# A change to a kernel

A Trainium2 kernel in Tile. Each change is traced through the code before it is run; then its result is given, and at the end why.

## The inputs

From the reference program:

~~~python
D_MODEL = 1024
BATCH = 1
SEQ = 1024
DEPTH = 1
GRID_W = 64
NA_HEADS = 8
NA_HEAD_DIM = 64
NA_WIN_ROWS_MAX = 8
NA_WIN_COLS = 16
DA_HEADS = 4
DA_HEAD_DIM = 64
NA_WIDTH = NA_HEADS * NA_HEAD_DIM
DA_WIDTH = DA_HEADS * 2 * DA_HEAD_DIM
MIX_WIDTH = NA_WIDTH + DA_WIDTH
IN_COLS = 3 * NA_WIDTH + 3 * DA_WIDTH
D_FF = -(-8 * D_MODEL // (3 * 256)) * 256
Q_BLOCK = 128
N_MOD = 6
RMS_EPS = 1e-6
kernel_name = "hybrid_na_diffattn_adaln_block"
_drawn_inputs = setup_inputs
def setup_inputs(seed: int = 0) -> dict:
    key = jax.random.key(seed)
    ks = jax.random.split(key, 20)
    f32 = jnp.float32
    L, D = DEPTH, D_MODEL
    def nrm(k, shape, scale):
        return jax.random.normal(k, shape, f32) * scale
    return {
        "x": nrm(ks[0], (BATCH, SEQ, D), 1.0),
        "c": nrm(ks[1], (BATCH, D), 1.0),
        "w_ada": nrm(ks[2], (L, D, N_MOD * D), 0.5 * D ** -0.5),
        "b_ada": nrm(ks[3], (L, N_MOD * D), 0.02),
        "g_mix": 1.0 + nrm(ks[4], (L, D), 0.02),
        "w_in": nrm(ks[5], (L, D, IN_COLS), D ** -0.5),
        "rpb": nrm(ks[6], (L, NA_HEADS, 2 * NA_WIN_ROWS_MAX - 1, 2 * NA_WIN_COLS - 1), 0.2),
        "lambda_q1": nrm(ks[7], (L, DA_HEAD_DIM), 0.1),
        "lambda_k1": nrm(ks[8], (L, DA_HEAD_DIM), 0.1),
        "lambda_q2": nrm(ks[9], (L, DA_HEAD_DIM), 0.1),
        "lambda_k2": nrm(ks[10], (L, DA_HEAD_DIM), 0.1),
        "subln_w": 1.0 + nrm(ks[11], (L, 2 * DA_HEAD_DIM), 0.02),
        "w_out": nrm(ks[12], (L, MIX_WIDTH, D), MIX_WIDTH ** -0.5),
        "g_ffn": 1.0 + nrm(ks[13], (L, D), 0.02),
        "w_gate_up": nrm(ks[14], (L, D, 2 * D_FF), D ** -0.5),
        "w_down": nrm(ks[15], (L, D_FF, D), D_FF ** -0.5),
        "g_final": 1.0 + nrm(ks[16], (D,), 0.02),
    }
def setup_inputs(seed=0):
    import zlib
    import numpy as np
    out = dict(_drawn_inputs(seed))
    spreads = {}
    factors = {'g_mix': 8.0,
     'rpb': 8.0,
     'lambda_q1': 64.0,
     'lambda_k1': 64.0,
     'lambda_q2': 23.481,
     'lambda_k2': 36.025,
     'subln_w': 26.623,
     'g_ffn': 8.0,
     'g_final': 8.187}
    for name, (base, spread) in spreads.items():
        noise = np.random.default_rng([zlib.crc32(name.encode()), seed]).standard_normal(out[name].shape)
        drawn = base * np.exp(spread * noise) if base else spread * noise
        out[name] = __import__('jax').numpy.asarray(drawn.astype(out[name].dtype))
    for name, factor in factors.items():
        out[name] = (out[name] * factor).astype(out[name].dtype)
    return out
~~~

## The kernel

This version passes the check below. Parts that the changes do not touch are left out, as marked.

~~~python
from contextlib import ExitStack
import ml_dtypes
import numpy as np
import concourse.bass as bass
import concourse.tile as tile
from concourse import mybir
from concourse._compat import with_exitstack
F32 = mybir.dt.float32
F32R = mybir.dt.float32r
BF16 = mybir.dt.bfloat16
F16 = mybir.dt.float16
AF = mybir.ActivationFunctionType
ALU = mybir.AluOpType
PSUM = bass.MemoryType.PSUM
DRAM = bass.MemoryType.DRAM
P = 128
D = 1024
S = 1024
NT = 8
KT = 8
DFF = 2816
NF = DFF // P
FG = 4
WB = 4
EPS = 1e-6
BIG = 1e30
FMAX = 3.4028234663852886e38
DOWN = 2.0 ** -40
LAMBDA_INIT = 0.8 - 0.6 * 1.0
SLOPES = [0.25, 0.0625, 0.015625, 0.00390625]
N_PAR = 65
def shape_constants():
    p = np.arange(P)
    pc, pr = p // 16, p % 16
    u, rk = np.arange(120), np.arange(16)
    dist = np.abs(64 * (pr[:, None, None] - rk[None, None, :]) + (pc[:, None, None] - (u[None, :, None] - 56)))
    dist = (SLOPES[0] * dist).reshape(P, 1920).astype(np.float16)
    def mask(i, j0, n):
        cq = 8 * i + pc
        ck = 8 * j0 + np.arange(n * 8)
        c0 = np.clip(cq - 8, 0, 48)
        r0 = np.clip(pr - 4, 0, 8)
        inc = (ck[None, :] >= c0[:, None]) & (ck[None, :] < c0[:, None] + 16)
        inr = (rk[None, :] >= r0[:, None]) & (rk[None, :] < r0[:, None] + 8)
        ok = inc[:, :, None] & inr[:, None, :]
        return np.where(ok, 0.0, BIG).reshape(P, n * P).astype(np.float32)
    masks = np.concatenate([mask(2, 1, 3), mask(0, 0, 2), mask(7, 6, 2)], axis=1).astype(ml_dtypes.bfloat16)
    eye = np.eye(P, dtype=np.float32)
    ident = np.concatenate([eye, eye[::-1]], axis=1)
    return {"dist": dist, "masks": masks, "ident": ident}
@with_exitstack
def block_kernel(ctx: ExitStack, tc: tile.TileContext, t: dict):
    nc = tc.nc
    V, A, G, PE, SY = nc.vector, nc.scalar, nc.gpsimd, nc.tensor, nc.sync
    x_v = t["x"].rearrange("(r c) d -> c r d", c=64)
# ... lines 56 to 61 left out
    cp = ctx.enter_context(tc.tile_pool(name="cp", bufs=1))
    gp = ctx.enter_context(tc.tile_pool(name="gp", bufs=1))
    sm = ctx.enter_context(tc.tile_pool(name="sm", bufs=1))
    ps = ctx.enter_context(tc.tile_pool(name="ps", bufs=1, space=PSUM))
    dr = ctx.enter_context(tc.tile_pool(name="dr", bufs=1, space=DRAM))
    def big(name):
        return ps.tile([P, 1024], F32, tag="big", bufs=3, name=name)
    def small(name):
        return ps.tile([P, 512], F32, tag="small", bufs=2, name=name)
    mx = ExitStack()
    mp = mx.enter_context(tc.tile_pool(name="mp", bufs=1))
    wp = mx.enter_context(tc.tile_pool(name="wp", bufs=WB))
    tp = ExitStack()
    dp = tp.enter_context(tc.tile_pool(name="dp", bufs=1))
    npool = tp.enter_context(tc.tile_pool(name="np", bufs=1))
    ident2 = cp.tile([P, 256], F32, name="ident2")
    SY.dma_start(out=ident2, in_=t["ident"])
    ident, anti = ident2[:, 0:128], ident2[:, 128:256]
    silc = cp.tile([P, KT], F32, name="silc")
    SY.dma_start(out=silc, in_=t["c"].rearrange("(p j) -> p j", j=KT))
    par = mp.tile([N_PAR, P], F32, tag="sq", bufs=4, name="par")
    SY.dma_start(out=par[0:8, :], in_=t["g_mix"].rearrange("(a b) -> a b", b=P))
    SY.dma_start(out=par[8:16, :], in_=t["g_ffn"].rearrange("(a b) -> a b", b=P))
    SY.dma_start(out=par[16:64, :], in_=t["b_ada"].rearrange("(a b) -> a b", b=P))
    SY.dma_start(out=par[64:65, :], in_=t["subln_w"].rearrange("(a b) -> a b", b=P))
    ones = cp.tile([P, P], F32, name="ones")
    G.memset(ones, 1.0)
    mean_e = cp.tile([P, 1], F32, name="mean_e")
    G.memset(mean_e, 1.0 / P)
    mhalf = cp.tile([P, 8], F32, name="mhalf")
    G.memset(mhalf, -0.5)
    A.activation(out=silc, in_=silc, func=AF.Silu)
    cols = cp.tile([P, N_PAR], F32, name="cols")
    pp = small("pp")
    PE.transpose(pp[:, 0:N_PAR], par, ident[0:N_PAR, 0:N_PAR])
    V.tensor_copy(out=cols, in_=pp[:, 0:N_PAR])
    cols1 = cp.tile([P, KT], F32, name="cols1")
    V.tensor_scalar(out=cols1, in0=cols[:, 24:32], scalar1=1.0, scalar2=None, op0=ALU.add)
    subw = cp.tile([P, 1], F32, name="subw")
    V.tensor_scalar(out=subw, in0=cols[:, 64:65], scalar1=1.0 - LAMBDA_INIT, scalar2=None, op0=ALU.mult)
    AB = cp.tile([P, 2, 2, KT], F32, name="AB")
    gcol = cp.tile([P, 2, KT], F32, name="gcol")
    def rstd_of(ssq, name):
        r = sm.tile([P, 2], F32, tag="rstd", bufs=6, name=name)
        G.tensor_scalar(out=r[:, 0:1], in0=ssq, scalar1=1.0 / D, scalar2=EPS, op0=ALU.mult, op1=ALU.add)
        G.tensor_tensor(out=r[:, 1:2], in0=r[:, 0:1], in1=mhalf[:, 0:1], op=ALU.pow)
        return r[:, 1:2]
    def split_w(raw, pool, name, **kw):
        kw = kw or {"tag": "w"}
        hi = pool.tile([P, 1024], F32R, name=f"{name}_h", **kw)
        lo = pool.tile([P, 1024], F32R, name=f"{name}_l", **kw)
        A.activation(out=hi, in_=raw, func=AF.Copy)
        G.tensor_tensor(out=lo, in0=raw, in1=hi.bitcast(F32), op=ALU.subtract)
        return hi, lo
    def modcols(acc, c0, ncol, dst, b0, g0, name):
        pm = small(name)
        for n in range(ncol):
            PE.matmul(pm[:, n:n + 1], acc[:, n * P:(n + 1) * P], ones[:, 0:1], start=True, stop=True)
        dst = dst[:, c0:c0 + ncol]
        V.tensor_tensor(out=dst, in0=pm[:, 0:ncol], in1=cols[:, b0 + c0:b0 + c0 + ncol], op=ALU.add)
        if g0 is not None:
            V.scalar_tensor_tensor(out=dst, in0=dst, scalar=1.0, in1=cols[:, g0 + c0:g0 + c0 + ncol],
                                   op0=ALU.add, op1=ALU.mult)
    MOD_DST = {2: (gcol[:, 0, :], None), 3: (AB[:, 1, 1, :], None), 4: (AB[:, 1, 0, :], 8), 5: (gcol[:, 1, :], None)}
    def bcast_cols(dst, src, pool, tag, nb, name):
        for n in range(2):
            dg = pool.tile([P, 512], F32, tag=tag, bufs=nb, name=f"{name}d{n}")
            pm = small(f"{name}b{n}")
            for e in range(4):
                V.tensor_scalar(out=dg[:, e * P:(e + 1) * P], in0=ident, scalar1=src[:, 4 * n + e:4 * n + e + 1],
                                scalar2=None, op0=ALU.mult)
                PE.matmul(pm[:, e * P:(e + 1) * P], ones, dg[:, e * P:(e + 1) * P], start=True, stop=True)
            A.activation(out=dst[:, n * 512:(n + 1) * 512], in_=pm, func=AF.Copy)
    o_dram = [dr.tile([P, S], F32, name=f"o_dram{c}") for c in range(8)]
    lamv = mp.tile([P, 4, 64], F32, tag="sq", bufs=4, name="lamv")
    for n, nm in enumerate(["lambda_q1", "lambda_k1", "lambda_q2", "lambda_k2"]):
        src = t[nm]
        SY.dma_start(out=lamv[:, n, :], in_=bass.AP(tensor=src.tensor, offset=src.offset, ap=[[0, P], [1, 64]]))
    lprod = mp.tile([P, 64], F32, tag="sq", bufs=4, name="lprod")
    lam = cp.tile([P, 4], F32, name="lam")
    for n in range(2):
        V.tensor_tensor_reduce(out=lprod, in0=lamv[:, 2 * n, :], in1=lamv[:, 2 * n + 1, :], scale=1.0, scalar=0.0,
                               op0=ALU.mult, op1=ALU.add, accum_out=lam[:, n:n + 1])
    A.activation(out=lam[:, 0:2], in_=lam[:, 0:2], func=AF.Exp)
    V.tensor_tensor(out=lam[:, 2:3], in0=lam[:, 1:2], in1=lam[:, 0:1], op=ALU.subtract)
    V.tensor_scalar(out=lam[:, 3:4], in0=lam[:, 2:3], scalar1=-LAMBDA_INIT, scalar2=None, op0=ALU.add)
    neglam = lam[:, 3:4]
    xT = [mp.tile([P, S], F32, tag="qk", bufs=10, name=f"xT{k}") for k in range(KT)]
    for i in range(NT):
        xt = mp.tile([P, D], F32, tag="p", bufs=4, name=f"x{i}")
        SY.dma_start(out=xt, in_=x_v[8 * i:8 * i + 8])
        junk = mp.tile([P, D], BF16, tag="sq", bufs=4, name=f"junk{i}")
        ssq = sm.tile([P, 1], F32, tag="ssq", bufs=4, name=f"ssq{i}")
        A.activation(out=junk, in_=xt, func=AF.Square, accum_out=ssq)
        r = rstd_of(ssq, f"rs{i}")
        V.tensor_scalar(out=xt, in0=xt, scalar1=r, scalar2=None, op0=ALU.mult)
        pt = big(f"xtp{i}")
        for k in range(KT):
            PE.transpose(pt[:, k * P:(k + 1) * P], xt[:, k * P:(k + 1) * P], ident)
        for k in range(KT):
            src, dst = pt[:, k * P:(k + 1) * P], xT[k][:, i * P:(i + 1) * P]
            if k % 2:
                V.tensor_copy(out=dst, in_=src)
            else:
                A.activation(out=dst, in_=src, func=AF.Copy)
    QB, KB, VB = 1536, 2048, 2560
    plan = [("c", QB), ("c", KB), ("c", QB + P), ("h", VB), ("h", VB), ("c", KB + P)]
    plan += [("c", QB + 2 * P), ("c", KB + 2 * P), ("h", VB + 256), ("h", VB + 256), ("c", QB + 3 * P), ("c", KB + 3 * P)]
    plan += [("c", 0), ("c", 512), ("h", 1024), ("h", 1024), ("c", P), ("c", 512 + P), ("c", 2 * P), ("c", 512 + 2 * P)]
    plan += [("h", 1280), ("h", 1280), ("c", 3 * P), ("c", 512 + 3 * P)]
    loaded = []
    def load_next(pool=None, **kw):
        n = len(loaded)
        if n >= len(plan):
            return
        kind, c0 = plan[n]
        raw = mp.tile([P, 1024], F32, tag="raw", bufs=2, name=f"w{n}_r")
        if kind == "c":
            SY.dma_start(out=raw.rearrange("p (k n) -> p k n", k=KT), in_=win_v[:, :, c0:c0 + P])
        else:
            kh = 1 if plan[n - 1] == plan[n] else 0
            SY.dma_start(out=raw.rearrange("p (k n) -> p k n", k=4), in_=win_v[:, 4 * kh:4 * kh + 4, c0:c0 + 256])
        loaded.append(split_w(raw, pool or wp, f"w{n}", **kw))
    used = [0]
    def next_w():
        while len(loaded) <= used[0]:
            load_next()
        used[0] += 1
        return loaded[used[0] - 1]
    wada_t = []
    for k in range(KT):
# ... lines 193 to 197 left out
        wt = src_pool.tile([P, KT, 256], F32, tag=tag, bufs=2 if k < 2 else 8, name=f"wada{k}")
        SY.dma_start(out=wt[:, :, 0:128], in_=wada_v[:, :, k * P:(k + 1) * P])
        SY.dma_start(out=wt[:, :, 128:256], in_=wada_v[:, :, D + k * P:D + (k + 1) * P])
        wada_t.append(wt)
    start_w = [next_w() for _ in range(3)]
    hh = [gp.tile([P, 2, S], F32R, tag="t8", bufs=8, name=f"hh{k}") for k in range(4)]
    hl = [gp.tile([P, 2, S], F32R, tag="t8", bufs=8, name=f"hl{k}") for k in range(4)]
    sps = [big(f"sps{n}") for n in range(3)]
    NDVE = 6
    for k in range(KT):
        acc = mp.tile([P, 256], F32, tag="sq", bufs=4, name=f"acc{k}")
        V.tensor_scalar(out=acc, in0=wada_t[k][:, 0, :], scalar1=silc[:, 0:1], scalar2=None, op0=ALU.mult)
# ... lines 210 to 213 left out
        for n in range(2):
            for j in range(NDVE, KT):
                PE.matmul(pm[:, n:n + 1], wada_t[k][:, j, n * P:(n + 1) * P], silc[:, j:j + 1],
                          start=(j == NDVE), stop=False)
            PE.matmul(pm[:, n:n + 1], acc[:, n * P:(n + 1) * P], ones[:, 0:1], start=False, stop=True)
        a_c, b_c = AB[:, 0, 0, k:k + 1], AB[:, 0, 1, k:k + 1]
        V.scalar_tensor_tensor(out=a_c, in0=pm[:, 1:2], scalar=cols1[:, k:k + 1], in1=cols[:, k:k + 1],
                               op0=ALU.add, op1=ALU.mult)
        V.tensor_tensor(out=b_c, in0=pm[:, 0:1], in1=cols[:, 16 + k:17 + k], op=ALU.add)
        xs = xT[k]
        hi, lo = hh[k // 2][:, k % 2, :], hl[k // 2][:, k % 2, :]
        A.activation(out=hi, in_=xs, func=AF.Identity, scale=a_c, bias=b_c)
        V.tensor_scalar(out=xs, in0=xs, scalar1=a_c, scalar2=b_c, op0=ALU.mult, op1=ALU.add)
        G.tensor_tensor(out=lo, in0=xs, in1=hi.bitcast(F32), op=ALU.subtract)
        for n in range(3):
            w_h, w_l = start_w[n]
            sl = slice(k * P, (k + 1) * P)
            for ti, (w, h) in enumerate([(w_h, hi), (w_l, hi), (w_h, lo)]):
                for hf in range(2):
                    PE.matmul(sps[n][:, hf * 512:(hf + 1) * 512], w[:, sl], h[:, hf * 512:(hf + 1) * 512],
                              start=(k == 0 and ti == 0), stop=(k == KT - 1 and ti == 2))
    def qk_t(name):
        return mp.tile([P, S], F32R, tag="qk", bufs=10, name=name)
    def evac_q(src, name):
        s0, s1 = qk_t(f"{name}_0"), qk_t(f"{name}_1")
        A.activation(out=s0[0:64, :], in_=src[0:64, :], func=AF.Copy, scale=-0.125)
        A.activation(out=s1[64:128, :], in_=src[64:128, :], func=AF.Copy, scale=-0.125)
        V.scalar_tensor_tensor(out=s0[64:128, :], in0=src[0:64, :], scalar=-0.125, in1=s0[0:64, :].bitcast(F32),
                               op0=ALU.mult, op1=ALU.subtract)
        V.scalar_tensor_tensor(out=s1[0:64, :], in0=src[64:128, :], scalar=-0.125, in1=s1[64:128, :].bitcast(F32),
                               op0=ALU.mult, op1=ALU.subtract)
        return s0, s1
    def evac_k(src, name):
        k0, k1, kl = qk_t(f"{name}_0"), qk_t(f"{name}_1"), qk_t(f"{name}_l")
        A.activation(out=k0[0:64, :], in_=src[0:64, :], func=AF.Copy)
        A.activation(out=k1[64:128, :], in_=src[64:128, :], func=AF.Copy)
        SY.dma_start(out=k0[64:128, :].bitcast(F32), in_=k0[0:64, :].bitcast(F32))
        SY.dma_start(out=k1[0:64, :].bitcast(F32), in_=k1[64:128, :].bitcast(F32))
        V.tensor_tensor(out=kl[0:64, :], in0=src[0:64, :], in1=k0[0:64, :].bitcast(F32), op=ALU.subtract)
        V.tensor_tensor(out=kl[64:128, :], in0=src[64:128, :], in1=k1[64:128, :].bitcast(F32), op=ALU.subtract)
        return k0, k1, kl
    qkv = {}
    def gen_qk(kind, key, name):
        w_h, w_l = next_w()
        load_next()
        out = big(name)
        for k in range(KT):
            sl = slice(k * P, (k + 1) * P)
            hi, lo = hh[k // 2][:, k % 2, :], hl[k // 2][:, k % 2, :]
            for ti, (w, h) in enumerate([(w_h, hi), (w_h, lo), (w_l, hi)]):
                for hf in range(2):
                    PE.matmul(out[:, hf * 512:(hf + 1) * 512], w[:, sl], h[:, hf * 512:(hf + 1) * 512],
                              start=(k == 0 and ti == 0), stop=(k == KT - 1 and ti == 2))
            yield 1.28
        qkv[key] = evac_q(out, name) if kind == "q" else evac_k(out, name)
    def gen_v(key, name, alloc, evac):
        ws = [next_w(), next_w()]
        load_next()
        vt = alloc()
        for half in range(2):
            out = big(f"{name}p{half}")
            for ii in range(4):
                i = half * 4 + ii
                for k in range(KT):
                    w_h, w_l = ws[k // 4]
                    sl = slice((k % 4) * 256, (k % 4 + 1) * 256)
                    hi = hh[k // 2][:, k % 2, i * P:(i + 1) * P]
                    lo = hl[k // 2][:, k % 2, i * P:(i + 1) * P]
                    for ti, (h, w) in enumerate([(hi, w_h), (lo, w_h), (hi, w_l)]):
                        PE.matmul(out[:, ii * 256:(ii + 1) * 256], h, w[:, sl],
                                  start=(k == 0 and ti == 0), stop=(k == KT - 1 and ti == 2))
                    if k % 2:
                        yield 0.65
            evac(vt, half, out)
        qkv[key] = vt
    def da_v_alloc(g):
        return lambda: [mp.tile([P, NT, 256], F32R, tag="v", bufs=2, name=f"v{z}{g}") for z in "hl"]
    def da_v_evac(vt, half, src):
        s = src.rearrange("p (a b) -> p a b", a=4)
        sl = slice(4 * half, 4 * half + 4)
        A.activation(out=vt[0][:, sl, :], in_=s, func=AF.Copy)
        V.tensor_tensor(out=vt[1][:, sl, :], in0=s, in1=vt[0][:, sl, :].bitcast(F32), op=ALU.subtract)
    def na_v_alloc(g):
        return lambda: [mp.tile([P, NT, 2, 2, 64], F32R, tag="v", bufs=2, name=f"nv{g}_{a}") for a in range(2)]
    def na_v_evac(vt, half, src):
        s = src.rearrange("p (a h b) -> p a h b", a=4, h=4)
        sl = slice(4 * half, 4 * half + 4)
        for a in range(2):
            for m in range(2):
                A.activation(out=vt[a][:, sl, m, 0, :], in_=s[:, :, 2 * a + m, :], func=AF.Copy)
                V.tensor_tensor(out=vt[a][:, sl, m, 1, :], in0=s[:, :, 2 * a + m, :],
                                in1=vt[a][:, sl, m, 0, :].bitcast(F32), op=ALU.subtract)
    def gen_tables(pr):
        tb = []
        for m in range(2):
            h = 2 * pr + m
            tz = mp.tile([P, 384], F32, tag="sq", bufs=4, name=f"tz{h}")
# ... lines 311 to 314 left out
            tbh = npool.tile([P, 896], F32, tag="tb", bufs=2, name=f"tb{h}")
            for d0, s0, n in ((0, 0, 384), (384, 128, 256), (640, 0, 256)):
                V.scalar_tensor_tensor(out=tbh[:, d0:d0 + n], in0=tpz[:, s0:s0 + n], scalar=-1.0,
                                       in1=masks[:, d0:d0 + n], op0=ALU.mult, op1=ALU.add)
            tb.append(tbh)
        qkv["tb", pr] = tb
        yield 0.7
    def gen_mod(which, n):
        dst, g0 = MOD_DST[which]
        acc = mp.tile([P, 512], F32, tag="sq", bufs=4, name=f"acc{which}{n}")
        c0 = which * D + 512 * n
        for jp in range(4):
            raw = mp.tile([P, 1024], F32, tag="raw", bufs=2, name=f"wm{which}{n}{jp}")
            rv = raw.rearrange("p (a n) -> p a n", a=2)
            SY.dma_start(out=rv, in_=wada_v[:, 2 * jp:2 * jp + 2, c0:c0 + 512])
            for a in range(2):
                j = 2 * jp + a
                A.activation(out=acc if j == 0 else rv[:, a, :], in_=rv[:, a, :], func=AF.Copy, scale=silc[:, j:j + 1])
                if j:
                    G.tensor_tensor(out=acc, in0=rv[:, a, :], in1=acc, op=ALU.add)
            yield
        modcols(acc, 4 * n, 4, dst, 16 + 8 * which, g0, f"mvp{which}{n}")
        yield
    queue = []
    def fill(us):
        while us > 0 and queue:
            try:
                us -= next(queue[0][1])
            except StopIteration:
                queue.pop(0)
    def need(key):
        while key not in qkv and queue:
            fill(0.01)
        assert key in qkv, key
    def add(key, gen):
        queue.append((key, gen))
    def scores(dst, m, qs, ks, kl, qsl, ksl):
        lo, hi = (0, 64) if m == 0 else (64, 128)
        PE.matmul(dst, qs[:, qsl], ks[:, ksl], start=True, stop=False)
        PE.matmul(dst, qs[lo:hi, qsl], kl[lo:hi, ksl], start=False, stop=True)
    def p_t(name):
        return mp.tile([P, S], F32, tag="p", bufs=4, name=name)
    def pt_t(name):
        return mp.tile([P, 4, 256], F32R, tag="pt", bufs=6, name=name)
    def o_stage(c):
        return mp.tile([P, 512], F32, tag="sq", bufs=4, name=f"o{c}")
    dist = dp.tile([P, 1920], F16, name="dist")
    SY.dma_start(out=dist, in_=t["dist"])
    class Da:
        def __init__(self, h, i):
            self.h, self.i = h, i
        def score(self):
# ... lines 367 to 372 left out
            self.st = sm.tile([P, 8], F32, tag="st", bufs=12, name=f"st{h}_{i}")
# ... lines 374 to 404 left out
        def pv(self, ats, pvs):
            h, i = self.h, self.i
            if i % 2 == 0:
                return
            need(("v", h // 2))
            vh, vl = qkv["v", h // 2]
            vsl = slice((h % 2) * P, (h % 2 + 1) * P)
            at_h, at_l = ats[h, i // 2]
            half, qp = i // 4, (i // 2) % 2
            if qp == 0:
                pvs[h, half] = small(f"pv{h}_{half}")
            dst = pvs[h, half][:, qp * 256:(qp + 1) * 256]
            for j in range(KT):
                for ti, (a, b) in enumerate([(vh, at_h), (vh, at_l), (vl, at_h)]):
                    PE.matmul(dst, a[:, j, vsl], b[j // 4][:, j % 4, :], start=(j == 0 and ti == 0),
                              stop=(j == KT - 1 and ti == 2))
            if qp == 1:
                self.sq = mp.tile([P, 512], F32, tag="sq", bufs=4, name=f"sq{h}_{half}")
                self.us = mp.tile([P, 512], F32, tag="sq", bufs=4, name=f"us{h}_{half}")
                A.activation(out=self.sq, in_=pvs[h, half], func=AF.Square, scale=DOWN)
                A.activation(out=self.us, in_=pvs[h, half], func=AF.Copy, scale=subw)
        def norm(self, units):
# ... lines 427 to 433 left out
            r = sm.tile([P, 20], F32, tag="rda", bufs=2, name=f"rda{h}_{half}")
# ... lines 435 to 443 left out
            dg = mp.tile([P, 512], F32, tag="sq", bufs=4, name=f"dg{h}_{half}")
# ... lines 445 to 448 left out
        def finish(self):
            h, i = self.h, self.i
            if i % 4 != 3:
                return
            half = i // 4
            bc = small(f"bc{h}_{half}")
            for e in range(4):
                PE.matmul(bc[:, e * P:(e + 1) * P], ones, self.dg[:, e * P:(e + 1) * P], start=True, stop=True)
            o = o_stage(f"{h}_{half}")
            V.tensor_tensor(out=o, in0=self.us, in1=bc, op=ALU.mult)
            SY.dma_start(out=o_dram[4 + h][:, half * 512:(half + 1) * 512], in_=o)
    class Na:
        def __init__(self, pr, i):
            self.h, self.i = 4 + pr, i
            self.pr = pr
        def score(self):
# ... lines 465 to 473 left out
            self.st = st = sm.tile([P, 8], F32, tag="st", bufs=12, name=f"nst{pr}_{i}")
            self.p = p = mp.tile([P, 2, 384], F32, tag="p", bufs=4, name=f"np{pr}_{i}")
# ... lines 476 to 509 left out
        def pv(self, ats, pvs):
            pr, i = self.pr, self.i
            if i % 2 == 0:
                return
            need(("nv", pr // 2))
            vt = qkv["nv", pr // 2][pr % 2]
            qp = i // 2
            pt_h, pt_l = ats[self.h, qp]
            pv = small(f"npv{pr}_{qp}")
            js = [jj for jj in range(4) if 0 <= 2 * qp - 1 + jj <= 7]
            for m in range(2):
                for jj in js:
                    for ti, pt in enumerate((pt_h, pt_l)):
                        PE.matmul(pv[:, m * 256:(m + 1) * 256], vt[:, 2 * qp - 1 + jj, m, :, :], pt[m][:, jj, :],
                                  start=(jj == js[0] and ti == 0), stop=(jj == js[-1] and ti == 1))
            tmp = mp.tile([P, 512], F32, tag="sq", bufs=4, name=f"ntmp{pr}_{qp}")
            A.activation(out=tmp[0:64, :], in_=pv[64:128, :], func=AF.Copy)
            if qp % 2 == 0:
                pvs[self.h, "o"] = o_stage(f"n{pr}_{qp}")
            o = pvs[self.h, "o"]
            for m in range(2):
                V.tensor_tensor(out=o[64 * m:64 * m + 64, (qp % 2) * 256:(qp % 2 + 1) * 256],
                                in0=pv[0:64, m * 256:(m + 1) * 256], in1=tmp[0:64, m * 256:(m + 1) * 256], op=ALU.add)
            if qp % 2:
                SY.dma_start(out=o_dram[pr][:, (qp // 2) * 512:(qp // 2 + 1) * 512], in_=o)
        def norm(self, units):
            pass
        def finish(self):
            pass
    masks = npool.tile([P, 896], BF16, name="masks")
    SY.dma_start(out=masks, in_=t["masks"])
# ... lines 541 to 561 left out
    def gen_mods():
        for which in (2, 3, 4, 5):
            for n in range(2):
                yield from gen_mod(which, n)
    mods = gen_mods()
    FILL = [30.7, 20.5, 41.0, 21.5, 42.0, 22.0, 42.0, 2.0]
    qkv["q", 0], qkv["k", 0] = evac_q(sps[0], "q0"), evac_k(sps[1], "k0")
    qkv["q", 1] = evac_q(sps[2], "q1")
    seq = [Da(h, i) for h in range(4) for i in range(NT)] + [Na(pr, i) for pr in range(4) for i in range(NT)]
    units = {(u.h, u.i): u for u in seq}
    ats, pvs = {}, {}
    enqueue(0)
    seq[0].score()
    for n, u in enumerate(seq):
        step = FILL[u.h] / NT
        if n + 1 < len(seq):
            nx = seq[n + 1]
# ... lines 579 to 594 left out
    for _ in mods:
# ... lines 596 to 598 left out
    seq[-1].pv(ats, pvs)
    tp.close()
    mx.close()
    lp = ctx.enter_context(tc.tile_pool(name="lp", bufs=1, reuse_waits="tile"))
    wl = ctx.enter_context(tc.tile_pool(name="wl", bufs=12, reuse_waits="tile"))
    gtm = lp.tile([P, D], F32, tag="gt", bufs=1, name="gtm")
    def raw_l(name):
        return lp.tile([P, 1024], F32, tag="raw", bufs=2, name=name)
    bcast_cols(gtm, gcol[:, 0, :], lp, "sil", 3, "gtm")
    ORD = [4, 5, 6, 7, 0, 1, 2, 3]
    oh = [[gp.tile([P, 4, 512], F32R, tag="t8", bufs=8, name=f"oh{a}{b}") for b in range(2)] for a in range(2)]
    ol = [[gp.tile([P, 4, 512], F32R, tag="t8", bufs=8, name=f"ol{a}{b}") for b in range(2)] for a in range(2)]
    for n, c in enumerate(ORD):
        raw = raw_l(f"oraw{c}")
        SY.dma_start(out=raw, in_=o_dram[c])
        for b in range(2):
            dh, dl = oh[n // 4][b][:, n % 4, :], ol[n // 4][b][:, n % 4, :]
            A.activation(out=dh, in_=raw[:, b * 512:(b + 1) * 512], func=AF.Copy)
            V.tensor_tensor(out=dl, in0=raw[:, b * 512:(b + 1) * 512], in1=dh.bitcast(F32), op=ALU.subtract)
    x1 = [lp.tile([P, D], F32, name=f"x1_{i}") for i in range(NT)]
    for i in range(NT):
        SY.dma_start(out=x1[i], in_=x_v[8 * i:8 * i + 8])
    ssq2 = sm.tile([P, NT], F32, tag="ssq2", bufs=1, name="ssq2")
    h2h = [[None, None], [None, None]]
    h2l = [[None, None], [None, None]]
    def norm2_half(b):
        pool, tag, nb = (lp, "o", 4) if b == 0 else (gp, "t8", 8)
        xn = []
        for i in range(4 * b, 4 * b + 4):
            r = rstd_of(ssq2[:, i:i + 1], f"r2_{i}")
            xt = wl.tile([P, D], F32, tag="w", name=f"xn{i}")
            V.tensor_scalar(out=xt, in0=x1[i], scalar1=r, scalar2=None, op0=ALU.mult)
            xn.append(xt)
        for kh in range(2):
            h2h[kh][b] = pool.tile([P, 4, 512], F32R, tag=tag, bufs=nb, name=f"h2h{kh}{b}")
            h2l[kh][b] = pool.tile([P, 4, 512], F32R, tag=tag, bufs=nb, name=f"h2l{kh}{b}")
            for kk in range(4):
                k = 4 * kh + kk
                tp2 = small(f"n2t{b}_{k}")
                for ii in range(4):
                    PE.transpose(tp2[:, ii * P:(ii + 1) * P], xn[ii][:, k * P:(k + 1) * P], ident)
                a_c, b_c = AB[:, 1, 0, k:k + 1], AB[:, 1, 1, k:k + 1]
                tt = lp.tile([P, 512], F32, tag="sil", bufs=3, name=f"n2v{b}_{k}")
                hi, lo = h2h[kh][b][:, kk, :], h2l[kh][b][:, kk, :]
                A.activation(out=hi, in_=tp2, func=AF.Identity, scale=a_c, bias=b_c)
                V.tensor_scalar(out=tt, in0=tp2, scalar1=a_c, scalar2=b_c, op0=ALU.mult, op1=ALU.add)
                V.tensor_tensor(out=lo, in0=tt, in1=hi.bitcast(F32), op=ALU.subtract)
    for dh in range(2):
        wo = []
        for n2 in range(4):
            raw = raw_l(f"wo{dh}_{n2}r")
            for a in range(2):
                SY.dma_start(out=raw[:, a * 512:(a + 1) * 512],
                             in_=wout_v[:, ORD[2 * n2 + a], dh * 512:(dh + 1) * 512])
            wo.append(split_w(raw, wl, f"wo{dh}_{n2}"))
        for ip in range(4):
            out = big(f"mo{dh}_{ip}")
            for e in range(2):
                i = 2 * ip + e
                dst = out[:, e * 512:(e + 1) * 512]
                isl = slice((i % 4) * P, (i % 4 + 1) * P)
                for n in range(8):
                    w_h, w_l = wo[n // 2]
                    wsl = slice((n % 2) * 512, (n % 2 + 1) * 512)
                    a_h, a_l = oh[n // 4][i // 4][:, n % 4, isl], ol[n // 4][i // 4][:, n % 4, isl]
                    for ti, (a, w) in enumerate([(a_h, w_h), (a_l, w_h), (a_h, w_l)]):
                        PE.matmul(dst, a, w[:, wsl], start=(n == 0 and ti == 0), stop=(n == 7 and ti == 2))
                dsl = slice(dh * 512, (dh + 1) * 512)
                tt = lp.tile([P, 512], F32, tag="sil", bufs=3, name=f"mt{dh}_{i}")
                V.tensor_tensor(out=tt, in0=dst, in1=gtm[:, dsl], op=ALU.mult)
                V.tensor_tensor(out=x1[i][:, dsl], in0=x1[i][:, dsl], in1=tt, op=ALU.add)
                if dh == 1:
                    junk = lp.tile([P, D], BF16, tag="sil", bufs=3, name=f"junk2_{i}")
                    A.activation(out=junk, in_=x1[i], func=AF.Square, accum_out=ssq2[:, i:i + 1])
            if dh == 1 and ip % 2 == 1:
                norm2_half(ip // 2)
    def gu_chunk(c0, name):
        raw = raw_l(f"{name}_r")
        SY.dma_start(out=raw.rearrange("p (k n) -> p k n", k=KT), in_=wgu_v[:, :, c0:c0 + P])
        return split_w(raw, wl, name)
    groups = [list(range(f, min(f + FG, NF))) for f in range(0, NF, FG)]
    for gi, fs in enumerate(groups):
        ah = [gp.tile([P, 4, 512], F32R, tag="t8", bufs=8, name=f"ah{gi}_{b}") for b in range(2)]
        al = [gp.tile([P, 4, 512], F32R, tag="t8", bufs=8, name=f"al{gi}_{b}") for b in range(2)]
        for fi, f in enumerate(fs):
            wg, wu = gu_chunk(f * P, f"wg{f}"), gu_chunk(DFF + f * P, f"wu{f}")
            for b in range(2):
# ... lines 686 to 693 left out
                sg = lp.tile([P, 512], F32, tag="sil", bufs=3, name=f"sg{f}_{b}")
                A.activation(out=sg, in_=gu[:, 0:512], func=AF.Silu)
                V.tensor_tensor(out=sg, in0=sg, in1=gu[:, 512:1024], op=ALU.mult)
                A.activation(out=ah[b][:, fi, :], in_=sg, func=AF.Copy)
                V.tensor_tensor(out=al[b][:, fi, :], in0=sg, in1=ah[b][:, fi, :].bitcast(F32), op=ALU.subtract)
        if gi == 0:
            gtf = lp.tile([P, D], F32, tag="gt", bufs=1, name="gtf")
            bcast_cols(gtf, gcol[:, 1, :], lp, "sil", 3, "gtf")
        wd = []
        for f in fs:
            raw = raw_l(f"wd{f}_r")
            SY.dma_start(out=raw, in_=wdn_v[f])
            wd.append(split_w(raw, wl, f"wd{f}"))
        if gi == len(groups) - 1:
            gfin = wl.tile([P, D], F32, tag="w", name="gfin")
            gs = t["g_final"]
            SY.dma_start(out=gfin, in_=bass.AP(tensor=gs.tensor, offset=gs.offset, ap=[[0, P], [1, D]]))
        for i in range(NT):
            out = big(f"dn{gi}_{i}")
            isl = slice((i % 4) * P, (i % 4 + 1) * P)
            for dh in range(2):
                dst = out[:, dh * 512:(dh + 1) * 512]
                for fi in range(len(fs)):
                    a_h, a_l = ah[i // 4][:, fi, isl], al[i // 4][:, fi, isl]
                    for ti, (a, w) in enumerate([(a_h, wd[fi][0]), (a_l, wd[fi][0]), (a_h, wd[fi][1])]):
                        PE.matmul(dst, a, w[:, dh * 512:(dh + 1) * 512], start=(fi == 0 and ti == 0),
                                  stop=(fi == len(fs) - 1 and ti == 2))
            dt_ = lp.tile([P, D], F32, tag="dt", bufs=1, name=f"dt{gi}_{i}")
            V.tensor_tensor(out=dt_, in0=out, in1=gtf, op=ALU.mult)
            V.tensor_tensor(out=x1[i], in0=x1[i], in1=dt_, op=ALU.add)
            if gi == len(groups) - 1:
                junk = lp.tile([P, D], BF16, tag="sil", bufs=3, name=f"junk3_{i}")
                ssq = sm.tile([P, 1], F32, tag="ssq", bufs=4, name=f"ssq3_{i}")
                A.activation(out=junk, in_=x1[i], func=AF.Square, accum_out=ssq)
                r = rstd_of(ssq, f"r3_{i}")
                V.scalar_tensor_tensor(out=x1[i], in0=x1[i], scalar=r, in1=gfin, op0=ALU.mult, op1=ALU.mult)
                SY.dma_start(out=o_v[8 * i:8 * i + 8], in_=x1[i])
_PARAMS = ["x", "c", "w_ada", "b_ada", "g_mix", "w_in", "rpb", "lambda_q1", "lambda_k1", "lambda_q2", "lambda_k2",
           "subln_w", "w_out", "g_ffn", "w_gate_up", "w_down", "g_final"]
def lay_out(inputs):
    a = {}
    for n in _PARAMS:
        v = np.asarray(inputs[n])
        a[n] = np.ascontiguousarray(v if n == "g_final" else v[0])
    z = np.pad(a["rpb"].transpose(0, 2, 1), ((0, 0), (0, 0), (0, 1))).reshape(8, 496)
    a["rpb"] = np.ascontiguousarray(np.pad(z, ((0, 0), (8, 8))))
    a.update(shape_constants())
    return a
def kernel(**inputs):
    import concourse.bacc as bacc
    from concourse.bass_utils import run_bass_kernel_spmd as run
    nc = bacc.Bacc("TRN2", target_bir_lowering=False, num_devices=1)
    arrays, args = {}, {}
    for n, a in lay_out(inputs).items():
        arrays[f"in_{n}_dram"] = a
        args[n] = nc.dram_tensor(f"in_{n}_dram", a.shape, mybir.dt.from_np(a.dtype), kind="ExternalInput").ap()
    out = nc.dram_tensor("out_0_dram", (S, D), F32, kind="ExternalOutput").ap()
    args["out"] = out
    with tile.TileContext(nc) as tc:
        block_kernel(tc, args)
    r = run(nc, [arrays], core_ids=[0])
    return r.results[0]["out_0_dram"].reshape(1, S, D)
~~~

## The check

Each version is built for the chip and then run in the instruction-level simulator with its race detector on. The run must end, and the outputs must be finite and agree with the reference within bounds. A version can fail by a data race, a semaphore race, a deadlock, NaN or inf, wrong values, a read of memory that it has not written, or a refusal by the build. The simulator fills memory that was never written with NaN and refuses most reads of bytes that still belong to an earlier tile. Tile gives a tile its slot at its first write; tiles of one tag take their slots in the order in which the code first writes them, while other ready work may be reordered; a deadlock over slots is found when the kernel is built.

## Change 1, to the kernel above

~~~diff
--- before.py
+++ after.py
@@ -68,22 +68,27 @@
         return ps.tile([P, 1024], F32, tag="big", bufs=3, name=name)
     def small(name):
         return ps.tile([P, 512], F32, tag="small", bufs=2, name=name)
+    def raw_t(name):
+        return gp.tile([P, 1024], F32, tag="raw", bufs=2, name=name)
     mx = ExitStack()
+    qp_ = mx.enter_context(tc.tile_pool(name="qkp", bufs=2))
     mp = mx.enter_context(tc.tile_pool(name="mp", bufs=1))
-    wp = mx.enter_context(tc.tile_pool(name="wp", bufs=WB))
     tp = ExitStack()
     dp = tp.enter_context(tc.tile_pool(name="dp", bufs=1))
     npool = tp.enter_context(tc.tile_pool(name="np", bufs=1))
+    x_in = []
     ident2 = cp.tile([P, 256], F32, name="ident2")
-    SY.dma_start(out=ident2, in_=t["ident"])
+    for i in range(NT):
+        tag, nb = ("p", 4) if i < 4 else ("pt", 6)
+        x_in.append(mp.tile([P, D], F32, tag=tag, bufs=nb, name=f"x{i}"))
+        SY.dma_start(out=x_in[i], in_=x_v[8 * i:8 * i + 8])
+        if i == 0:
+            SY.dma_start(out=ident2, in_=t["ident"])
     ident, anti = ident2[:, 0:128], ident2[:, 128:256]
     silc = cp.tile([P, KT], F32, name="silc")
-    SY.dma_start(out=silc, in_=t["c"].rearrange("(p j) -> p j", j=KT))
+    G.dma_start(out=silc, in_=t["c"].rearrange("(p j) -> p j", j=KT))
     par = mp.tile([N_PAR, P], F32, tag="sq", bufs=4, name="par")
-    SY.dma_start(out=par[0:8, :], in_=t["g_mix"].rearrange("(a b) -> a b", b=P))
-    SY.dma_start(out=par[8:16, :], in_=t["g_ffn"].rearrange("(a b) -> a b", b=P))
-    SY.dma_start(out=par[16:64, :], in_=t["b_ada"].rearrange("(a b) -> a b", b=P))
-    SY.dma_start(out=par[64:65, :], in_=t["subln_w"].rearrange("(a b) -> a b", b=P))
+    G.dma_start(out=par, in_=t["rows"])
     ones = cp.tile([P, P], F32, name="ones")
     G.memset(ones, 1.0)
     mean_e = cp.tile([P, 1], F32, name="mean_e")
@@ -107,7 +112,7 @@
         G.tensor_tensor(out=r[:, 1:2], in0=r[:, 0:1], in1=mhalf[:, 0:1], op=ALU.pow)
         return r[:, 1:2]
     def split_w(raw, pool, name, **kw):
-        kw = kw or {"tag": "w"}
+        kw = kw or {"tag": "w", "bufs": WB}
         hi = pool.tile([P, 1024], F32R, name=f"{name}_h", **kw)
         lo = pool.tile([P, 1024], F32R, name=f"{name}_l", **kw)
         A.activation(out=hi, in_=raw, func=AF.Copy)
@@ -134,9 +139,8 @@
             A.activation(out=dst[:, n * 512:(n + 1) * 512], in_=pm, func=AF.Copy)
     o_dram = [dr.tile([P, S], F32, name=f"o_dram{c}") for c in range(8)]
     lamv = mp.tile([P, 4, 64], F32, tag="sq", bufs=4, name="lamv")
-    for n, nm in enumerate(["lambda_q1", "lambda_k1", "lambda_q2", "lambda_k2"]):
-        src = t[nm]
-        SY.dma_start(out=lamv[:, n, :], in_=bass.AP(tensor=src.tensor, offset=src.offset, ap=[[0, P], [1, 64]]))
+    lsrc = t["lambdas"]
+    G.dma_start(out=lamv, in_=bass.AP(tensor=lsrc.tensor, offset=lsrc.offset, ap=[[0, P], [64, 4], [1, 64]]))
     lprod = mp.tile([P, 64], F32, tag="sq", bufs=4, name="lprod")
     lam = cp.tile([P, 4], F32, name="lam")
     for n in range(2):
@@ -146,10 +150,9 @@
     V.tensor_tensor(out=lam[:, 2:3], in0=lam[:, 1:2], in1=lam[:, 0:1], op=ALU.subtract)
     V.tensor_scalar(out=lam[:, 3:4], in0=lam[:, 2:3], scalar1=-LAMBDA_INIT, scalar2=None, op0=ALU.add)
     neglam = lam[:, 3:4]
-    xT = [mp.tile([P, S], F32, tag="qk", bufs=10, name=f"xT{k}") for k in range(KT)]
+    xT = [qp_.tile([P, 4, KT, P], F32, tag="qk", name=f"xT{b}") for b in range(2)]
     for i in range(NT):
-        xt = mp.tile([P, D], F32, tag="p", bufs=4, name=f"x{i}")
-        SY.dma_start(out=xt, in_=x_v[8 * i:8 * i + 8])
+        xt = x_in[i]
         junk = mp.tile([P, D], BF16, tag="sq", bufs=4, name=f"junk{i}")
         ssq = sm.tile([P, 1], F32, tag="ssq", bufs=4, name=f"ssq{i}")
         A.activation(out=junk, in_=xt, func=AF.Square, accum_out=ssq)
@@ -158,12 +161,8 @@
         pt = big(f"xtp{i}")
         for k in range(KT):
             PE.transpose(pt[:, k * P:(k + 1) * P], xt[:, k * P:(k + 1) * P], ident)
-        for k in range(KT):
-            src, dst = pt[:, k * P:(k + 1) * P], xT[k][:, i * P:(i + 1) * P]
-            if k % 2:
-                V.tensor_copy(out=dst, in_=src)
-            else:
-                A.activation(out=dst, in_=src, func=AF.Copy)
+        dst = xT[i // 4][:, i % 4, :, :].rearrange("p a b -> p (a b)")
+        V.tensor_copy(out=dst, in_=pt)
     QB, KB, VB = 1536, 2048, 2560
     plan = [("c", QB), ("c", KB), ("c", QB + P), ("h", VB), ("h", VB), ("c", KB + P)]
     plan += [("c", QB + 2 * P), ("c", KB + 2 * P), ("h", VB + 256), ("h", VB + 256), ("c", QB + 3 * P), ("c", KB + 3 * P)]
@@ -175,13 +174,13 @@
         if n >= len(plan):
             return
         kind, c0 = plan[n]
-        raw = mp.tile([P, 1024], F32, tag="raw", bufs=2, name=f"w{n}_r")
+        raw = raw_t(f"w{n}_r")
         if kind == "c":
             SY.dma_start(out=raw.rearrange("p (k n) -> p k n", k=KT), in_=win_v[:, :, c0:c0 + P])
         else:
             kh = 1 if plan[n - 1] == plan[n] else 0
             SY.dma_start(out=raw.rearrange("p (k n) -> p k n", k=4), in_=win_v[:, 4 * kh:4 * kh + 4, c0:c0 + 256])
-        loaded.append(split_w(raw, pool or wp, f"w{n}", **kw))
+        loaded.append(split_w(raw, pool or gp, f"w{n}", **kw))
     used = [0]
     def next_w():
         while len(loaded) <= used[0]:
@@ -220,11 +219,14 @@
         V.scalar_tensor_tensor(out=a_c, in0=pm[:, 1:2], scalar=cols1[:, k:k + 1], in1=cols[:, k:k + 1],
                                op0=ALU.add, op1=ALU.mult)
         V.tensor_tensor(out=b_c, in0=pm[:, 0:1], in1=cols[:, 16 + k:17 + k], op=ALU.add)
-        xs = xT[k]
         hi, lo = hh[k // 2][:, k % 2, :], hl[k // 2][:, k % 2, :]
-        A.activation(out=hi, in_=xs, func=AF.Identity, scale=a_c, bias=b_c)
-        V.tensor_scalar(out=xs, in0=xs, scalar1=a_c, scalar2=b_c, op0=ALU.mult, op1=ALU.add)
-        G.tensor_tensor(out=lo, in0=xs, in1=hi.bitcast(F32), op=ALU.subtract)
+        for b in range(2):
+            xs = xT[b][:, :, k, :]
+            hb = hi[:, b * 512:(b + 1) * 512].rearrange("p (a b) -> p a b", a=4)
+            lb = lo[:, b * 512:(b + 1) * 512].rearrange("p (a b) -> p a b", a=4)
+            A.activation(out=hb, in_=xs, func=AF.Identity, scale=a_c, bias=b_c)
+            V.tensor_scalar(out=xs, in0=xs, scalar1=a_c, scalar2=b_c, op0=ALU.mult, op1=ALU.add)
+            G.tensor_tensor(out=lb, in0=xs, in1=hb.bitcast(F32), op=ALU.subtract)
         for n in range(3):
             w_h, w_l = start_w[n]
             sl = slice(k * P, (k + 1) * P)
@@ -232,10 +234,13 @@
                 for hf in range(2):
                     PE.matmul(sps[n][:, hf * 512:(hf + 1) * 512], w[:, sl], h[:, hf * 512:(hf + 1) * 512],
                               start=(k == 0 and ti == 0), stop=(k == KT - 1 and ti == 2))
-    def qk_t(name):
-        return mp.tile([P, S], F32R, tag="qk", bufs=10, name=name)
-    def evac_q(src, name):
-        s0, s1 = qk_t(f"{name}_0"), qk_t(f"{name}_1")
+    heads = {}
+    def qk_t(key, slot):
+        if key not in heads:
+            heads[key] = qp_.tile([P, 5, S], F32R, tag="qk", name=f"qk{key}")
+        return heads[key][:, slot, :]
+    def evac_q(src, key):
+        s0, s1 = qk_t(key, 0), qk_t(key, 1)
         A.activation(out=s0[0:64, :], in_=src[0:64, :], func=AF.Copy, scale=-0.125)
         A.activation(out=s1[64:128, :], in_=src[64:128, :], func=AF.Copy, scale=-0.125)
         V.scalar_tensor_tensor(out=s0[64:128, :], in0=src[0:64, :], scalar=-0.125, in1=s0[0:64, :].bitcast(F32),
@@ -243,8 +248,8 @@
         V.scalar_tensor_tensor(out=s1[0:64, :], in0=src[64:128, :], scalar=-0.125, in1=s1[64:128, :].bitcast(F32),
                                op0=ALU.mult, op1=ALU.subtract)
         return s0, s1
-    def evac_k(src, name):
-        k0, k1, kl = qk_t(f"{name}_0"), qk_t(f"{name}_1"), qk_t(f"{name}_l")
+    def evac_k(src, key):
+        k0, k1, kl = qk_t(key, 2), qk_t(key, 3), qk_t(key, 4)
         A.activation(out=k0[0:64, :], in_=src[0:64, :], func=AF.Copy)
         A.activation(out=k1[64:128, :], in_=src[64:128, :], func=AF.Copy)
         SY.dma_start(out=k0[64:128, :].bitcast(F32), in_=k0[0:64, :].bitcast(F32))
@@ -265,7 +270,8 @@
                     PE.matmul(out[:, hf * 512:(hf + 1) * 512], w[:, sl], h[:, hf * 512:(hf + 1) * 512],
                               start=(k == 0 and ti == 0), stop=(k == KT - 1 and ti == 2))
             yield 1.28
-        qkv[key] = evac_q(out, name) if kind == "q" else evac_k(out, name)
+        hd = key[1] + (4 if key[0][0] == "n" else 0)
+        qkv[key] = evac_q(out, hd) if kind == "q" else evac_k(out, hd)
     def gen_v(key, name, alloc, evac):
         ws = [next_w(), next_w()]
         load_next()
@@ -324,7 +330,7 @@
         acc = mp.tile([P, 512], F32, tag="sq", bufs=4, name=f"acc{which}{n}")
         c0 = which * D + 512 * n
         for jp in range(4):
-            raw = mp.tile([P, 1024], F32, tag="raw", bufs=2, name=f"wm{which}{n}{jp}")
+            raw = raw_t(f"wm{which}{n}{jp}")
             rv = raw.rearrange("p (a n) -> p a n", a=2)
             SY.dma_start(out=rv, in_=wada_v[:, 2 * jp:2 * jp + 2, c0:c0 + 512])
             for a in range(2):
@@ -565,8 +571,8 @@
                 yield from gen_mod(which, n)
     mods = gen_mods()
     FILL = [30.7, 20.5, 41.0, 21.5, 42.0, 22.0, 42.0, 2.0]
-    qkv["q", 0], qkv["k", 0] = evac_q(sps[0], "q0"), evac_k(sps[1], "k0")
-    qkv["q", 1] = evac_q(sps[2], "q1")
+    qkv["q", 0], qkv["k", 0] = evac_q(sps[0], 0), evac_k(sps[1], 0)
+    qkv["q", 1] = evac_q(sps[2], 1)
     seq = [Da(h, i) for h in range(4) for i in range(NT)] + [Na(pr, i) for pr in range(4) for i in range(NT)]
     units = {(u.h, u.i): u for u in seq}
     ats, pvs = {}, {}
@@ -599,17 +605,22 @@
     seq[-1].pv(ats, pvs)
     tp.close()
     mx.close()
+    wl = ctx.enter_context(tc.tile_pool(name="wl", bufs=8, reuse_waits="tile"))
     lp = ctx.enter_context(tc.tile_pool(name="lp", bufs=1, reuse_waits="tile"))
-    wl = ctx.enter_context(tc.tile_pool(name="wl", bufs=12, reuse_waits="tile"))
     gtm = lp.tile([P, D], F32, tag="gt", bufs=1, name="gtm")
-    def raw_l(name):
-        return lp.tile([P, 1024], F32, tag="raw", bufs=2, name=name)
+    pairs = [0]
+    def split_l(raw, name):
+        n = pairs[0] % 6
+        pairs[0] += 1
+        if n < 2:
+            return split_w(raw, gp, name)
+        return split_w(raw, wl, name, tag="w")
     bcast_cols(gtm, gcol[:, 0, :], lp, "sil", 3, "gtm")
     ORD = [4, 5, 6, 7, 0, 1, 2, 3]
     oh = [[gp.tile([P, 4, 512], F32R, tag="t8", bufs=8, name=f"oh{a}{b}") for b in range(2)] for a in range(2)]
     ol = [[gp.tile([P, 4, 512], F32R, tag="t8", bufs=8, name=f"ol{a}{b}") for b in range(2)] for a in range(2)]
     for n, c in enumerate(ORD):
-        raw = raw_l(f"oraw{c}")
+        raw = raw_t(f"oraw{c}")
         SY.dma_start(out=raw, in_=o_dram[c])
         for b in range(2):
             dh, dl = oh[n // 4][b][:, n % 4, :], ol[n // 4][b][:, n % 4, :]
@@ -621,36 +632,42 @@
     ssq2 = sm.tile([P, NT], F32, tag="ssq2", bufs=1, name="ssq2")
     h2h = [[None, None], [None, None]]
     h2l = [[None, None], [None, None]]
-    def norm2_half(b):
-        pool, tag, nb = (lp, "o", 4) if b == 0 else (gp, "t8", 8)
-        xn = []
-        for i in range(4 * b, 4 * b + 4):
-            r = rstd_of(ssq2[:, i:i + 1], f"r2_{i}")
-            xt = wl.tile([P, D], F32, tag="w", name=f"xn{i}")
-            V.tensor_scalar(out=xt, in0=x1[i], scalar1=r, scalar2=None, op0=ALU.mult)
-            xn.append(xt)
+    for b, (pool, tag, nb) in enumerate([(lp, "o", 4), (gp, "t8", 8)]):
         for kh in range(2):
             h2h[kh][b] = pool.tile([P, 4, 512], F32R, tag=tag, bufs=nb, name=f"h2h{kh}{b}")
             h2l[kh][b] = pool.tile([P, 4, 512], F32R, tag=tag, bufs=nb, name=f"h2l{kh}{b}")
-            for kk in range(4):
-                k = 4 * kh + kk
-                tp2 = small(f"n2t{b}_{k}")
-                for ii in range(4):
-                    PE.transpose(tp2[:, ii * P:(ii + 1) * P], xn[ii][:, k * P:(k + 1) * P], ident)
+    def norm2_pair(ip):
+        b, xn = ip // 2, []
+        for i in (2 * ip, 2 * ip + 1):
+            r = rstd_of(ssq2[:, i:i + 1], f"r2_{i}")
+            xt = lp.tile([P, D], F32, tag="dt", bufs=2, name=f"xn{i}")
+            V.tensor_scalar(out=xt, in0=x1[i], scalar1=r, scalar2=None, op0=ALU.mult)
+            xn.append(xt)
+        for kp in range(4):
+            tp2 = small(f"n2t{ip}_{kp}")
+            for kk in range(2):
+                k = 2 * kp + kk
+                for ii in range(2):
+                    PE.transpose(tp2[:, (2 * kk + ii) * P:(2 * kk + ii + 1) * P], xn[ii][:, k * P:(k + 1) * P], ident)
+            tt = lp.tile([P, 512], F32, tag="sil", bufs=3, name=f"n2v{ip}_{kp}")
+            for kk in range(2):
+                k = 2 * kp + kk
                 a_c, b_c = AB[:, 1, 0, k:k + 1], AB[:, 1, 1, k:k + 1]
-                tt = lp.tile([P, 512], F32, tag="sil", bufs=3, name=f"n2v{b}_{k}")
-                hi, lo = h2h[kh][b][:, kk, :], h2l[kh][b][:, kk, :]
-                A.activation(out=hi, in_=tp2, func=AF.Identity, scale=a_c, bias=b_c)
-                V.tensor_scalar(out=tt, in0=tp2, scalar1=a_c, scalar2=b_c, op0=ALU.mult, op1=ALU.add)
-                V.tensor_tensor(out=lo, in0=tt, in1=hi.bitcast(F32), op=ALU.subtract)
+                csl = slice((ip % 2) * 256, (ip % 2 + 1) * 256)
+                hi, lo = h2h[k // 4][b][:, k % 4, csl], h2l[k // 4][b][:, k % 4, csl]
+                src, tv = tp2[:, kk * 256:(kk + 1) * 256], tt[:, kk * 256:(kk + 1) * 256]
+                A.activation(out=hi, in_=src, func=AF.Identity, scale=a_c, bias=b_c)
+                V.tensor_scalar(out=tv, in0=src, scalar1=a_c, scalar2=b_c, op0=ALU.mult, op1=ALU.add)
+                eng = G if kk else V
+                eng.tensor_tensor(out=lo, in0=tv, in1=hi.bitcast(F32), op=ALU.subtract)
     for dh in range(2):
         wo = []
         for n2 in range(4):
-            raw = raw_l(f"wo{dh}_{n2}r")
+            raw = raw_t(f"wo{dh}_{n2}r")
             for a in range(2):
                 SY.dma_start(out=raw[:, a * 512:(a + 1) * 512],
                              in_=wout_v[:, ORD[2 * n2 + a], dh * 512:(dh + 1) * 512])
-            wo.append(split_w(raw, wl, f"wo{dh}_{n2}"))
+            wo.append(split_l(raw, f"wo{dh}_{n2}"))
         for ip in range(4):
             out = big(f"mo{dh}_{ip}")
             for e in range(2):
@@ -670,12 +687,12 @@
                 if dh == 1:
                     junk = lp.tile([P, D], BF16, tag="sil", bufs=3, name=f"junk2_{i}")
                     A.activation(out=junk, in_=x1[i], func=AF.Square, accum_out=ssq2[:, i:i + 1])
-            if dh == 1 and ip % 2 == 1:
-                norm2_half(ip // 2)
+            if dh == 1:
+                norm2_pair(ip)
     def gu_chunk(c0, name):
-        raw = raw_l(f"{name}_r")
+        raw = raw_t(f"{name}_r")
         SY.dma_start(out=raw.rearrange("p (k n) -> p k n", k=KT), in_=wgu_v[:, :, c0:c0 + P])
-        return split_w(raw, wl, name)
+        return split_l(raw, name)
     groups = [list(range(f, min(f + FG, NF))) for f in range(0, NF, FG)]
     for gi, fs in enumerate(groups):
         ah = [gp.tile([P, 4, 512], F32R, tag="t8", bufs=8, name=f"ah{gi}_{b}") for b in range(2)]
@@ -701,11 +718,11 @@
             bcast_cols(gtf, gcol[:, 1, :], lp, "sil", 3, "gtf")
         wd = []
         for f in fs:
-            raw = raw_l(f"wd{f}_r")
+            raw = raw_t(f"wd{f}_r")
             SY.dma_start(out=raw, in_=wdn_v[f])
-            wd.append(split_w(raw, wl, f"wd{f}"))
+            wd.append(split_l(raw, f"wd{f}"))
         if gi == len(groups) - 1:
-            gfin = wl.tile([P, D], F32, tag="w", name="gfin")
+            gfin = raw_t("gfin")
             gs = t["g_final"]
             SY.dma_start(out=gfin, in_=bass.AP(tensor=gs.tensor, offset=gs.offset, ap=[[0, P], [1, D]]))
         for i in range(NT):
@@ -718,7 +735,7 @@
                     for ti, (a, w) in enumerate([(a_h, wd[fi][0]), (a_l, wd[fi][0]), (a_h, wd[fi][1])]):
                         PE.matmul(dst, a, w[:, dh * 512:(dh + 1) * 512], start=(fi == 0 and ti == 0),
                                   stop=(fi == len(fs) - 1 and ti == 2))
-            dt_ = lp.tile([P, D], F32, tag="dt", bufs=1, name=f"dt{gi}_{i}")
+            dt_ = lp.tile([P, D], F32, tag="dt", bufs=2, name=f"dt{gi}_{i}")
             V.tensor_tensor(out=dt_, in0=out, in1=gtf, op=ALU.mult)
             V.tensor_tensor(out=x1[i], in0=x1[i], in1=dt_, op=ALU.add)
             if gi == len(groups) - 1:
@@ -737,6 +754,8 @@
         a[n] = np.ascontiguousarray(v if n == "g_final" else v[0])
     z = np.pad(a["rpb"].transpose(0, 2, 1), ((0, 0), (0, 0), (0, 1))).reshape(8, 496)
     a["rpb"] = np.ascontiguousarray(np.pad(z, ((0, 0), (8, 8))))
+    a["rows"] = np.concatenate([a.pop(n).reshape(-1, P) for n in ("g_mix", "g_ffn", "b_ada", "subln_w")])
+    a["lambdas"] = np.stack([a.pop(n) for n in ("lambda_q1", "lambda_k1", "lambda_q2", "lambda_k2")])
     a.update(shape_constants())
     return a
 def kernel(**inputs):
~~~

### Trace

1. The hunks, in order.
- Setup: `raw_t` (gp, tag "raw", 2 x 4 KiB) appears; pool `qkp` (bufs 2) is added; `wp` goes. x0..x7 load early into mp tags "p" (4) and "pt" (6). `silc`, `par` and `lamv` come by `G.dma_start`, from new arrays "rows" and "lambdas".
- `split_w`: the default becomes tag "w", bufs `WB`=4; `load_next` defaults to gp.
- `xT`: two tiles [P,4,8,128], one `V.tensor_copy` per row block. The hi/lo split runs twice per k.
- `qk_t`: one [P,5,1024] tile per head, tag "qk".
- Second phase: `wl` falls to 8 and opens before `lp`; `split_l` rotates 6 pairs over gp and wl; `raw_l` becomes `raw_t`; `gfin` uses it.
- `norm2_half` becomes `norm2_pair`, called after every ip; `xn` uses tag "dt", now bufs 2; half of the lo subtractions go to G.
- `lay_out`: "rows" and "lambdas" replace seven arrays.

2. Do "rows" and "lambdas" hold what is read? The concatenation is g_mix (8 rows of 128), g_ffn (8), b_ada (6144/128 = 48), subln_w (1): 65 rows, the old layout of `par`. `cols[:, 16+k]`, `cols[:, 24:32]` and `cols[:, 64:65]` still meet the same data. "lambdas" is [4,64] in order q1, k1, q2, k2, and `[[0, P], [64, 4], [1, 64]]` fills `lamv[:, n, :]`. `kernel` builds arguments from the keys of `lay_out`, so both names exist before use. No cast occurs, and GpSimd may issue plain DMAs. The printed code no longer reads the popped names; lines 56 to 61 are left out.

3. Do the early x loads have slots? x0..x3 fill the four "p" slots; x4..x7 take 4 of 6 "pt" slots; all are 4 KiB. Each x is released after its eight transposes and its Square, which need only `ident` and `rstd_of`. A later "pt" tile may wait for x4, but x4 waits for no "pt" tile. Lines 193 to 197, which may load weights with their own tag, are left out. Nothing printed makes a cycle.

4. xT indices. For i=0, `xT[0][:, 0]` gets 8 k-blocks from `pt`; for i=5, `xT[1][:, 1]`; for i=7, `xT[1][:, 3]`. The copy reads 1024 fp32 over two PSUM banks on V; the advanced-details page of the Trainium skill allows one instruction to read several banks. Reader: `xT[b][:, :, k, :]` is [P,4,128]. `hi[:, b*512:(b+1)*512]` reshaped with a=4 puts row block i at 512b + 128(i%4) = 128i, as before. k=0 and k=7 both address written data. The in-place `V.tensor_scalar` uses one pattern for input and output, so no partial overlap arises. A reads xs before V rewrites it, a WAR that Tile orders. G then reads xs and hb, both SBUF.

5. Head tiles. The slot is max(16, 20) = 20 KiB, twice: 40 KiB, equal to ten old 4 KiB slots. xT0 and xT1 hold both; after k=7 they are released, and `evac_q(sps[0], 0)` and `evac_q(sps[2], 1)` take them. The evacuations do not feed the k loop, so no wait points back.
Does key 2 need head 0 before its last score? FILL[0]=30.7 covers v0 (32 x 0.65) plus k1 (8 x 1.28), about 31; FILL[1]=20.5 covers q2 and k2. Head 0's eight scores are coded by then, since `seq[n + 1]` is scored ahead. `enqueue` and the loop body are left out, but plan order agrees: q2 follows k1. Previously q2's tiles also waited for q0's last read, and k0 and kl are read by the same score, so the wait is no earlier. The slots 0,1 for q and 2,3,4 for k are disjoint, and each half (0:64, 64:128) is written before `scores` reads it. NA keys add 4 when the name begins with "n"; their spelling is in the left-out `enqueue`.

6. Space, first phase. gp grows by 8 + 16 while mp loses 8 + 40, `wp` loses 16 and `qkp` gains 40: net zero. The passing layout fitted, and the pools close in reverse order of opening.

7. Space, second phase, in bytes per partition. gp: t8 65536 + raw 8192 + w 16384 = 90112. lp: gt 4096, sil 6144, x1 32768, o 32768, dt 8192 = 83968. wl: 32768. Sum 206848. Printed cp tiles, rounded to 32, come to about 2208 (ident2 1024, ones 512, cols 288, others 384); printed sm tags to about 928. Total 209984. The SBUF page of the Trainium skill gives about 208 KiB usable, 212992. About 3000 remain; the increase over before is 4096.

8. Weight rotation. Six pairs: 0 and 1 in gp's four "w" slots, 2 to 5 in wl's eight. Pairs 0..3 are wo for dh=0, 4..7 for dh=1. Pair 6 reuses pair 0, last read in dh=0 code, which precedes it. A full group uses 12 pairs: 8 gate/up, then 4 `wd` live together, within six. The last group uses 6. `gfin` is the final raw allocation; one slot stays held and nothing printed asks for another.

9. Suspicion: `norm2_pair(2)` first writes `h2h[kh][1]` in "t8" before ip=3 has read `oh[*][1]`. Are slots free? The eight t8 slots hold oh and ol, [a][b] for a, b in 0..1. In dh=1, ip=0 and 1 finish i=0..3, the last readers of the four b=0 tiles. So four slots are free at ip=2, and exactly four are needed: h2h and h2l for kh=0,1. The remaining four stay with ip=3. Allocation is from a free pool, so which slot numbers these are does not matter. `norm2_pair(3)` writes the other columns of the same tiles and needs none. Later `ah`/`al` take the other four after ip=3. The fit is exact, and closes.

10. norm2 layout. ip=0, kp=0: transposes go to (2kk+ii)*128 = 0,128,256,384; src for kk=1 is 256:512. Columns: csl = (ip%2)*256 and ii*128, equal to (i%4)*128. For ip=3, i=6,7 give columns 256:512 of b=1; all 512 columns of every k%4 are written by ips 2b and 2b+1. G reads `tv` and `hi` in SBUF, never tp2. A and V both read one tp2 bank, which Tile serializes. Both "dt" xn tiles are released by transposes before the next pair's; "sil" tiles are each freed by their own pair's work.

11. `ssq2` columns 2ip and 2ip+1 are written by Square just before `norm2_pair(ip)`; `x1[i]` has both dh halves by then. The final `dt_` pair rotates freely.

12. Weighing: no fault follows from the printed lines. The riskiest access is the early first write of `h2h[kh][1]`, closed by the b=0 oh/ol tiles having their last read at ip=1. Remaining risk lies in left-out lines (weights at 193 to 197, `enqueue`) and the 3 KB of room. The forecast is that it passes.

Verdict before the run: it passes the check (chance of passing: 82 in 100).

### Result

The version passed the check.

## Why change 1 passed

A near version deadlocked:

~~~text
DeadlockException: Deadlock detected!
Tile wo0_2_h_5791 (needed by I-5793, InstActivation from kernel.py::118) is waiting for a slot of tag 'w' of pool 'gp' (bufs=4); all of that tag's slots are held by wo0_0_h_5777, wo0_0_l_5778, wo0_1_h_5784, wo0_1_l_5785.
Tile mo0_3_5967 (needed by I-5968, InstMatmult from kernel.py::675) is waiting for a slot of tag 'big' of pool 'ps' (bufs=3); all of that tag's slots are held by mo0_0_5802, mo0_1_5857, mo0_2_5912.
Tile wo1_2r_6036 (needed by I-6037, InstDMACopy from kernel.py::661) is waiting for a slot of tag 'raw' of pool 'gp' (bufs=2); all of that tag's slots are held by wo0_2r_5788, wo1_1r_6029.
[cut]
~~~

From that version to this one (the hunks that bear on the fault; 4 others are left out):

~~~diff
--- before.py
+++ after.py
@@ -611,6 +611,7 @@
     pairs = [0]
     def split_l(raw, name):
+        n = pairs[0] % 6
         pairs[0] += 1
-        if pairs[0] <= 2 or pairs[0] % 3 == 0:
+        if n < 2:
             return split_w(raw, gp, name)
         return split_w(raw, wl, name, tag="w")
~~~

The easiest thing to break was the split of weight pairs between two pools. Every output of the `wo` loop runs `w_h, w_l = wo[n // 2]` for n 0 to 7, so all four pairs stay live until `ip` 3.

`n = pairs[0] % 6` with `if n < 2` puts pairs 0 and 1 in gp's four "w" slots and pairs 2 to 5 in wl's eight. Any six consecutive pairs fit. From pair 6 on, a reused slot belongs to a pair six earlier: pair 6, `wo1_2`, takes over from `wo0_0`, whose last read is coded before it.

The near version tested `pairs[0] <= 2 or pairs[0] % 3 == 0` after the increment, so counts 1, 2 and 3 all went to gp. That needs six slots of four. The message says so: `wo0_2_h_5791` waits for "w" of gp, held by the `wo0_0` and `wo0_1` tiles. Their last readers are the matmuls of `mo0_3`, which waits for a "big" slot; those are held by `mo0_0` to `mo0_2`, whose sums cannot finish without `wo0_2`.

So the wait of `mo0_3_5967` for "big" is a link of the cycle; that of `wo1_2r_6036` for "raw" is likely a consequence. The rule, that a tile waits until its tag has a released slot, comes from the message and the check's text. The build stopped, so no program reached a chip.

The trace in hindsight. Step 8 decided it: six rotating pairs, with four `wo` or four `wd` live together.

Step 1 is false in "replace seven arrays": `lay_out` pops four names for "rows" and four for "lambdas", eight in all. It is also loose in two places: `silc` still reads `t["c"]`, not a new array, and `norm2_pair` is called after every `ip` only when `dh == 1`. Step 3 is false in "which need only `ident` and `rstd_of`": the Square also needs a "sq" slot for `junk` and an `ssq` slot, and the transposes need a "big" slot. No printed cycle follows from these.

The sums of step 7 recount to 209984 bytes, about 3000 below the about 208 KiB usable. The pass settles the space, the slot order and the exact "t8" fit of step 9. Step 5 rested partly on the left-out `enqueue` and loop body, and step 3 on the left-out weight loads.

To carry over. When a change spreads weight tiles over two pools by a counter, list which pool each tile of one simultaneously live set takes, with the counter's value at the test, and compare each pool's share with its slots.
